# A change to a kernel

A Trainium2 kernel in Tile. Each change is traced through the code before it is run; then its result is given, and at the end why.

## The inputs

From the reference program:

~~~python
D_MODEL = 2048
BATCH = 1
SEQ = 256
DEPTH = 1
A_HEADS = 8
A_HEAD_DIM = 128
A_WIDTH = A_HEADS * A_HEAD_DIM
MOBA_BLOCK = 256
MOBA_TOPK = 3
MOBA_QBLOCK = 64
R_HEADS = 4
R_QK_DIM = 256
R_V_DIM = 512
R_QK_WIDTH = R_HEADS * R_QK_DIM
R_V_WIDTH = R_HEADS * R_V_DIM
R_CHUNK = 256
_FF_RAW = -(-8 * D_MODEL // 3)
D_FF = -(-_FF_RAW // 256) * 256
EPS = 1e-6
SEQ_ALIGN = 256
kernel_name = "moba_retention_gated_hybrid"
_drawn_inputs = setup_inputs
def setup_inputs(seed: int = 0) -> dict:
    key = jax.random.key(seed)
    ks = jax.random.split(key, 12)
    _, in_cols = _split_points()
    f32 = jnp.float32
    def w(k, shape, fan_in):
        return jax.random.normal(k, shape, f32) * (fan_in ** -0.5)
    def gain(k, shape):
        return 1.0 + 0.02 * jax.random.normal(k, shape, f32)
    return {
        "x": jax.random.normal(ks[0], (BATCH, SEQ, D_MODEL), f32),
        "w_in": w(ks[1], (DEPTH, D_MODEL, in_cols), D_MODEL),
        "w_o_attn": w(ks[2], (DEPTH, A_WIDTH, D_MODEL), A_WIDTH),
        "w_o_ret": w(ks[3], (DEPTH, R_V_WIDTH, D_MODEL), R_V_WIDTH),
        "w_out": w(ks[4], (DEPTH, D_MODEL, D_MODEL), D_MODEL),
        "q_norm": gain(ks[5], (DEPTH, A_HEAD_DIM)),
        "k_norm": gain(ks[6], (DEPTH, A_HEAD_DIM)),
        "norm_mix": gain(ks[7], (DEPTH, D_MODEL)),
        "norm_ffn": gain(ks[8], (DEPTH, D_MODEL)),
        "w_ffn_in": w(ks[9], (DEPTH, D_MODEL, 2 * D_FF), D_MODEL),
        "w_ffn_out": w(ks[10], (DEPTH, D_FF, D_MODEL), D_FF),
    }
def setup_inputs(seed=0):
    import zlib
    import numpy as np
    out = dict(_drawn_inputs(seed))
    spreads = {}
    factors = {'q_norm': 8.0, 'k_norm': 8.0, 'norm_mix': 3.675, 'norm_ffn': 4.09}
    for name, (base, spread) in spreads.items():
        noise = np.random.default_rng([zlib.crc32(name.encode()), seed]).standard_normal(out[name].shape)
        drawn = base * np.exp(spread * noise) if base else spread * noise
        out[name] = __import__('jax').numpy.asarray(drawn.astype(out[name].dtype))
    for name, factor in factors.items():
        out[name] = (out[name] * factor).astype(out[name].dtype)
    return out
~~~

## The kernel

This version passes the check below.

~~~python
import math
from contextlib import ExitStack
import concourse.bass as bass
import concourse.tile as tile
from concourse import mybir
from concourse._compat import with_exitstack
from concourse.masks import make_identity
F32 = mybir.dt.float32
F32R = mybir.dt.float32r
AF = mybir.ActivationFunctionType
ALU = mybir.AluOpType
AX = mybir.AxisListType
PSUM = bass.MemoryType.PSUM
P = 128
S = 256
NB = S // P
D = 2048
NK = D // P
NC = 512
AH, AD = 8, 128
RH, RD, RV = 4, 256, 512
FF = 5632
NJ = FF // NC
NF = FF // P
EPS = 1e-6
FAR = 1e30
LOAD_KT = 4
FIRST = 4
WARM = 9
SPLIT_KT = 2
LOAD_AHEAD = 8
SPLIT_AHEAD = 3
@with_exitstack
def hybrid_layer_kernel(ctx, tc, xt, x, w_in, w_oa, w_or, w_out, qg, kg, gm, gf, w_fi, w_fo, out):
    nc = tc.nc
    const = ctx.enter_context(tc.tile_pool(name="const", bufs=1))
    big = ctx.enter_context(tc.tile_pool(name="big", bufs=1))
    wp = ctx.enter_context(tc.tile_pool(name="wp", bufs=1))
    ep = ctx.enter_context(tc.tile_pool(name="ep", bufs=1))
    sp = ctx.enter_context(tc.tile_pool(name="sp", bufs=1))
    ps = ctx.enter_context(tc.tile_pool(name="ps", bufs=1, space=PSUM))
    count = [0]
    def nm(s):
        count[0] += 1
        return f"{s}_{count[0]}"
    def unit(dt=F32R, shape=(P, 2048)):
        return big.tile(list(shape), dt, tag="u", bufs=14, name=nm("u"))
    def pair():
        return ep.tile([P, NB, NC], F32, tag="e", bufs=6, name=nm("e"))
    def small(w):
        return sp.tile([P, w], F32, tag="s", bufs=24, name=nm("s"))
    def bank():
        return ps.tile([P, NC], F32, tag="sd", bufs=4, name=nm("sd"))
    def split(hi, lo, src, scale=None):
        if scale is None:
            nc.scalar.activation(hi, src, AF.Copy)
            nc.vector.tensor_tensor(lo, src, hi, op=ALU.subtract)
        else:
            nc.scalar.activation(hi, src, AF.Copy, scale=scale)
            nc.vector.scalar_tensor_tensor(lo, src, scale, hi, op0=ALU.mult, op1=ALU.subtract)
    def mm3(o, lhs, rhs, start=True, stop=True):
        (lh, ll), (rh, rl) = lhs, rhs
        nc.tensor.matmul(o, lh, rh, start=start, stop=False)
        nc.tensor.matmul(o, lh, rl, start=False, stop=False)
        nc.tensor.matmul(o, ll, rh, start=False, stop=stop)
    def rsqrt(a, w):
        r = small(w)
        t = small(w)
        nc.scalar.activation(r, a, AF.Sqrt)
        nc.vector.reciprocal(r, r)
        nc.vector.tensor_tensor(t, r, r, op=ALU.mult)
        nc.vector.tensor_tensor(t, t, a, op=ALU.mult)
        nc.vector.tensor_scalar(t, t, -0.5, 1.5, op0=ALU.mult, op1=ALU.add)
        nc.vector.tensor_tensor(r, r, t, op=ALU.mult)
        return r
    chunks = []
    groups = []
    def add_chunk(w, cols, kts, lhs, evac, before=None):
        ci = len(chunks)
        chunks.append(dict(w=w, cols=cols, kts=kts, lhs=lhs, evac=evac, before=before))
        j = 0
        while j < len(kts):
            n = 1 if ci == 0 and j < FIRST else SPLIT_KT
            i = j - j % LOAD_KT
            groups.append(dict(c=ci, first=(j == 0), last=(j + n >= len(kts)), load=i, off=j - i, n=n, j=j))
            j += n
    raws = {}
    def emit_load(g):
        G = groups[g]
        C = chunks[G["c"]]
        key = (G["c"], G["load"])
        if key in raws:
            return
        kts = C["kts"][G["load"]:G["load"] + LOAD_KT]
        t = wp.tile([P, LOAD_KT, NC], F32, tag="raw", bufs=3, name=nm("raw"))
        step = groups[g]["n"] if G["c"] == 0 else LOAD_KT
        for k in range(0, len(kts), step):
            kk = kts[k:k + step]
            n = len(kk)
            c0 = 0
            for a, ln in C["cols"]:
                src = C["w"][kk[0] * P:(kk[0] + n) * P, a:a + ln].rearrange("(k p) n -> p k n", p=P)
                nc.sync.dma_start(t[:, k:k + n, c0:c0 + ln], src)
                c0 += ln
            if G["c"] == 0:
                load_xt(G["load"] + k, n)
        raws[key] = t
    parts = {}
    def emit_split(g):
        G = groups[g]
        t = raws[(G["c"], G["load"])]
        hi = wp.tile([P, SPLIT_KT, NC], F32R, tag="hi", bufs=SPLIT_AHEAD + 1, name=nm("wh"))
        lo = wp.tile([P, SPLIT_KT, NC], F32R, tag="lo", bufs=SPLIT_AHEAD + 1, name=nm("wl"))
        n = G["n"]
        split(hi[:, 0:n, :], lo[:, 0:n, :], t[:, G["off"]:G["off"] + n, :])
        parts[g] = (hi, lo)
    acc = {}
    def emit_mm(g):
        G = groups[g]
        C = chunks[G["c"]]
        if G["first"]:
            acc[G["c"]] = [ps.tile([P, NC], F32, tag="pm", bufs=4, name=nm("pm")) for _ in range(NB)]
        hi, lo = parts.pop(g)
        n = G["n"]
        for b in range(NB):
            o = acc[G["c"]][b]
            bs = slice(b * P, (b + 1) * P)
            for i in range(n):
                lh, ll = C["lhs"](C["kts"][G["j"] + i])
                mm3(o, (lh[:, bs], ll[:, bs]), (hi[:, i, :], lo[:, i, :]),
                    start=G["first"] and i == 0, stop=G["last"] and i == n - 1)
    jobs = []
    now = [0]
    def later(d, fn, *a):
        count[0] += 1
        jobs.append((now[0] + d, count[0], fn, a))
    def run_jobs(upto):
        while True:
            due = [j for j in jobs if j[0] <= upto]
            if not due:
                return
            j = min(due, key=lambda j: j[:2])
            jobs.remove(j)
            j[2](*j[3])
    g_mix = const.tile([P, NK], F32, name="g_mix")
    g_ffn = const.tile([P, NK], F32, name="g_ffn")
    nc.gpsimd.dma_start(g_mix, gm)
    zero = const.tile([P, NC], mybir.dt.bfloat16, name="zero")
    nc.vector.memset(zero, 0.0)
    warm = small(4)
    nc.scalar.activation(warm, zero[:, 0:4], AF.Copy)
    wb = bank()
    for _ in range(WARM):
        nc.tensor.matmul(wb, zero[:, 0:P], zero, start=True, stop=True)
    xtv = xt.rearrange("p (k s) -> p k s", s=S)
    hT = [(unit(shape=(P, 8, S)), unit(shape=(P, 8, S))) for _ in range(2)]
    xraw = {}
    def load_xt(kt, n):
        if kt % 4 == 0:
            xraw[kt // 4] = pair().rearrange("p b (k s) -> p (b k) s", s=S)
        nc.sync.dma_start(xraw[kt // 4][:, kt % 4:kt % 4 + n, :], xtv[:, kt:kt + n, :])
    def split_xt(kt):
        h, l = hT[kt // 8]
        split(h[:, kt % 8, :], l[:, kt % 8, :], xraw[kt // 4][:, kt % 4, :], scale=g_mix[:, kt:kt + 1])
    def lhs_h(kt):
        h, l = hT[kt // 8]
        return h[:, kt % 8, :], l[:, kt % 8, :]
    ident = const.tile([P, P], F32, name="ident")
    rel = const.tile([P, 3 * P], F32, name="rel")
    dec = const.tile([P, RH, S], F32, name="dec")
    gqk = const.tile([P, 2], F32, name="gqk")
    rstd = const.tile([P, NB], F32, name="rstd")
    rstd_q = const.tile([P, NB], F32, name="rstd_q")
    rstd_n = const.tile([P, NB], F32, name="rstd_n")
    rstd_c = const.tile([P, NB], F32, name="rstd_c")
    rstd2 = const.tile([P, NB], F32, name="rstd2")
    ss = const.tile([P, NB], F32, name="ss")
    ss2 = const.tile([P, NB, 4], F32, name="ss2")
    def build_consts():
        nc.gpsimd.dma_start(g_ffn, gf)
        nc.gpsimd.dma_start(gqk[:, 0:1], qg)
        nc.gpsimd.dma_start(gqk[:, 1:2], kg)
        make_identity(nc, ident)
        nc.gpsimd.iota(rel[:, 0:P], pattern=[[-1, P]], base=0, channel_multiplier=1, allow_small_or_imprecise_dtypes=True)
        nc.gpsimd.iota(rel[:, P:3 * P], pattern=[[-1, 2 * P]], base=P, channel_multiplier=1, allow_small_or_imprecise_dtypes=True)
        nc.gpsimd.affine_select(out=rel[:, 0:P], in_=rel[:, 0:P], compare_op=ALU.is_ge, fill=FAR, base=0,
                                pattern=[[-1, P]], channel_multiplier=1)
        nc.gpsimd.affine_select(out=rel[:, P:3 * P], in_=rel[:, P:3 * P], compare_op=ALU.is_ge, fill=FAR, base=P,
                                pattern=[[-1, 2 * P]], channel_multiplier=1)
        d = pair()[:, 0, 0:S]
        nc.gpsimd.iota(d, pattern=[[1, S]], base=0, channel_multiplier=-1, allow_small_or_imprecise_dtypes=True)
        for h in range(RH):
            nc.scalar.activation(dec[:, h, :], d, AF.Exp, scale=math.log(1.0 - 2.0 ** (-5.0 - h)))
            nc.gpsimd.affine_select(out=dec[:, h, :], in_=dec[:, h, :], compare_op=ALU.is_ge, fill=0.0, base=0,
                                    pattern=[[1, S]], channel_multiplier=-1)
    xrow = {}
    def load_x():
        for b in range(NB):
            xrow[b] = unit(F32)
            nc.sync.dma_start(xrow[b], x[b * P:(b + 1) * P, :])
    def stats():
        for b in range(NB):
            t = unit(F32)
            nc.scalar.activation(t, xrow[b], AF.Square, accum_out=ss[:, b:b + 1])
        a = small(NB)
        nc.vector.tensor_scalar(a, ss, 1.0 / D, EPS, op0=ALU.mult, op1=ALU.add)
        r = rsqrt(a, NB)
        nc.vector.tensor_copy(rstd, r)
        nc.vector.tensor_scalar(rstd_q, r, AD ** -0.5, None, op0=ALU.mult)
        nc.vector.tensor_tensor(rstd_n, r, r, op=ALU.mult)
        nc.vector.tensor_scalar(rstd_c, rstd_n, RD ** -0.5, None, op0=ALU.mult)
        nc.vector.tensor_scalar(rstd_n, rstd_n, 1.0 / AD, None, op0=ALU.mult)
        xrow.clear()
        nc.gpsimd.tensor_tensor(gqk[:, 0:1], gqk[:, 0:1], gqk[:, 1:2], op=ALU.mult)
    def split4(hi, lo, src, scale, i):
        k = slice(2 * i, 2 * i + 2)
        if isinstance(scale, list):
            for j in (2 * i, 2 * i + 1):
                split(hi[:, j, :], lo[:, j, :], src[:, j, :], scale[j])
        else:
            split(hi[:, k, :], lo[:, k, :], src[:, k, :], scale)
    def transposed(d, tok, hi, lo, scale=None):
        raw = pair().rearrange("p b (k s) -> p (b k) s", s=S)
        for f in range(4):
            later(d + f, transposed_rows, tok, raw, f)
        for i in range(2):
            later(d + 4 + i, split4, hi, lo, raw, scale, i)
    def transposed_rows(tok, raw, f):
        o = raw[f * 32:(f + 1) * 32].rearrange("p k (b q t) -> p b k q t", b=NB, t=32)
        for q in range(4):
            i = tok[q * 32:(q + 1) * 32].rearrange("p b (k f) -> p b k f", f=P)
            nc.vector.transpose(o[:, :, :, q, :], i[:, :, :, f * 32:(f + 1) * 32])
    oaT = [unit(shape=(P, AH, S)) for _ in range(2)]
    def lhs_oa(kt):
        return oaT[0][:, kt, :], oaT[1][:, kt, :]
    att = {}
    def ev_qk(a, is_k):
        def f(pm):
            A = att.setdefault(a, {})
            tok = pair()
            ssq = small(NB * 4)
            for b in range(NB):
                nc.scalar.activation(tok[:, b, :], pm[b], AF.Copy)
            q2 = pair()
            nc.vector.tensor_tensor(q2, tok, tok, op=ALU.mult)
            nc.vector.tensor_reduce(ssq, q2.rearrange("p b (h d) -> p (b h) d", d=AD), axis=AX.X, op=ALU.add)
            for b in range(NB):
                nc.vector.tensor_scalar(ssq[:, b * 4:(b + 1) * 4], ssq[:, b * 4:(b + 1) * 4],
                                        rstd_n[:, b:b + 1], EPS, op0=ALU.mult, op1=ALU.add)
            r = rsqrt(ssq, NB * 4)
            rr = sp.tile([P, NB * 4], F32, tag="rr", bufs=4, name=nm("rr"))
            for b in range(NB):
                nc.vector.tensor_scalar(rr[:, b * 4:(b + 1) * 4], r[:, b * 4:(b + 1) * 4],
                                        (rstd if is_k else rstd_q)[:, b:b + 1], None, op0=ALU.mult)
            if is_k:
                t3 = tok.rearrange("p b (h d) -> p (b h) d", d=AD)
                nc.vector.tensor_tensor(t3, t3, rr.unsqueeze(2).to_broadcast([P, NB * 4, AD]), op=ALU.mult)
            else:
                A["rq"] = rr
            u = unit(shape=(P, 2, 4, S))
            A["k" if is_k else "q"] = u
            transposed(3 if is_k else 2, tok, u[:, 0], u[:, 1], gqk[:, 0:1] if is_k else None)
        return f
    def ev_va(a):
        def f(pm):
            A = att[a]
            u = unit(shape=(P, 2, NB, NC))
            for b in range(NB):
                split(u[:, 0, b, :], u[:, 1, b, :], pm[b], rstd[:, b:b + 1])
            A["v"] = u
            for h in range(4):
                later(2 + 2 * h, att_scores, a, h)
        return f
    def att_scores(a, h):
        A = att[a]
        hh = a * 4 + h
        e = pair()
        bias = e[:, 0, 0:3 * P]
        nc.gpsimd.tensor_scalar(bias, rel, -(0.5 ** (hh + 1)), None, op0=ALU.mult)
        q, k = A["q"], A["k"]
        t = bank()
        for b in range(NB):
            o = t[:, b * P:b * P + (b + 1) * P]
            mm3(o, (q[:, 0, h, b * P:(b + 1) * P], q[:, 1, h, b * P:(b + 1) * P]),
                (k[:, 0, h, 0:(b + 1) * P], k[:, 1, h, 0:(b + 1) * P]))
        p = e[:, 1, 0:3 * P]
        mx = small(2)
        sm = small(2)
        for b in range(NB):
            c = slice(b * P, b * P + (b + 1) * P)
            nc.vector.scalar_tensor_tensor(p[:, c], t[:, c], A["rq"][:, b * 4 + h:b * 4 + h + 1], bias[:, c],
                                           op0=ALU.mult, op1=ALU.add)
            nc.vector.tensor_reduce(mx[:, b:b + 1], p[:, c], axis=AX.X, op=ALU.max)
        nc.vector.tensor_scalar(mx, mx, -1.0, None, op0=ALU.mult)
        for b in range(NB):
            c = slice(b * P, b * P + (b + 1) * P)
            nc.scalar.activation(p[:, c], p[:, c], AF.Exp, bias=mx[:, b:b + 1], accum_out=sm[:, b:b + 1])
        nc.vector.reciprocal(sm, sm)
        for b in range(NB):
            c = slice(b * P, b * P + (b + 1) * P)
            nc.vector.tensor_scalar(p[:, c], p[:, c], sm[:, b:b + 1], None, op0=ALU.mult)
        later(4, att_t, a, h, p)
    def att_t(a, h, p):
        t = bank()
        for i, c in enumerate((0, 1, 2)):
            nc.tensor.transpose(t[:, i * P:(i + 1) * P], p[:, c * P:(c + 1) * P], ident)
        pt = [sp.tile([P, 3 * P], F32R, tag="pt", bufs=4, name=nm("pt")) for _ in range(2)]
        split(pt[0], pt[1], t[:, 0:3 * P])
        later(2, att_pv, a, h, pt)
    def att_pv(a, h, pt):
        v = att[a]["v"]
        hs = slice(h * AD, (h + 1) * AD)
        t = bank()
        mm3(t[:, 0:S], (v[:, 0, 0, hs], v[:, 1, 0, hs]), (pt[0][:, 0:S], pt[1][:, 0:S]), stop=False)
        mm3(t[:, P:S], (v[:, 0, 1, hs], v[:, 1, 1, hs]), (pt[0][:, S:3 * P], pt[1][:, S:3 * P]), start=False)
        hh = a * 4 + h
        split(oaT[0][:, hh, :], oaT[1][:, hh, :], t[:, 0:S])
    orT = {}
    def lhs_or(kt):
        h, l = orT[kt // 8]
        return h[:, kt % 8, :], l[:, kt % 8, :]
    ret = {}
    def ev_rqk(h):
        def f(pm):
            R = ret.setdefault(h, {})
            tok = pair()
            for b in range(NB):
                nc.scalar.activation(tok[:, b, :], pm[b], AF.Copy)
            u = unit(shape=(P, 2, 4, S))
            R["qk"] = u
            transposed(2, tok, u[:, 0], u[:, 1])
        return f
    def ev_rv(h):
        def f(pm):
            R = ret[h]
            u = unit(shape=(P, 2, NB, NC))
            for b in range(NB):
                split(u[:, 0, b, :], u[:, 1, b, :], pm[b])
            R["v"] = u
            later(1, ret_inner, h)
        return f
    def ret_inner(h):
        u = ret[h]["qk"]
        t = bank()
        for j in range(NB):
            o = t[:, 0:S] if j == 0 else t[:, S:S + P]
            for d in range(2):
                mm3(o, (u[:, 0, 2 + d, j * P:(j + 1) * P], u[:, 1, 2 + d, j * P:(j + 1) * P]),
                    (u[:, 0, d, j * P:S], u[:, 1, d, j * P:S]), start=(d == 0), stop=(d == 1))
        p = pair()[:, 0, 0:3 * P]
        for j in range(NB):
            c = slice(0, S) if j == 0 else slice(S, S + P)
            nc.vector.scalar_tensor_tensor(p[:, c], t[:, c], rstd_c[:, j:j + 1], dec[:, h, 0:S - j * P],
                                           op0=ALU.mult, op1=ALU.mult)
        pt = [sp.tile([P, 3 * P], F32R, tag="pt", bufs=4, name=nm("pt")) for _ in range(2)]
        split(pt[0], pt[1], p)
        later(2, ret_out, h, pt)
    def ret_out(h, pt):
        v = ret[h]["v"]
        y = pair()
        st = small(NB * 6)
        mv = sp.tile([P, NB, 2], F32, tag="mv", bufs=4, name=nm("mv"))
        for b in range(NB):
            t = bank()
            for j in range(b + 1):
                c = slice(b * P, (b + 1) * P) if j == 0 else slice(S, S + P)
                mm3(t, (pt[0][:, c], pt[1][:, c]), (v[:, 0, j, :], v[:, 1, j, :]), start=(j == 0), stop=(j == b))
            e = y[:, b, :]
            nc.scalar.activation(e, t, AF.Copy, scale=rstd[:, b:b + 1])
            nc.vector.bn_stats(st[:, b * 6:(b + 1) * 6], e)
            nc.vector.bn_aggr(mv[:, b, :], st[:, b * 6:(b + 1) * 6])
        va = small(NB)
        nc.vector.tensor_scalar(va, mv[:, :, 1], EPS, None, op0=ALU.add)
        r = rsqrt(va, NB)
        for b in range(NB):
            nc.vector.tensor_scalar(y[:, b, :], y[:, b, :], mv[:, b, 0:1], r[:, b:b + 1], op0=ALU.subtract, op1=ALU.mult)
        ret[h]["y"] = y
    def ev_gr(h):
        def f(pm):
            y = ret[h]["y"]
            t = pair()
            for b in range(NB):
                nc.scalar.activation(t[:, b, :], pm[b], AF.Silu, scale=rstd[:, b:b + 1])
            nc.vector.tensor_tensor(y, y, t, op=ALU.mult)
            if h % 2 == 0:
                orT[h // 2] = [unit(shape=(P, 8, S)) for _ in range(2)]
            hi, lo = orT[h // 2]
            k = slice(h % 2 * 4, h % 2 * 4 + 4)
            transposed(2, y, hi[:, k, :], lo[:, k, :])
        return f
    gates = {}
    def ev_gate(n, which):
        def f(pm):
            t = pair()
            for b in range(NB):
                nc.scalar.activation(t[:, b, :], pm[b], AF.Sigmoid, scale=rstd[:, b:b + 1])
            gates[n, which] = t
        return f
    def ev_o(n, which):
        def f(pm):
            t = gates[n, which]
            for b in range(NB):
                nc.vector.tensor_tensor(t[:, b, :], pm[b], t[:, b, :], op=ALU.mult)
            if which == "r":
                ta = gates.pop((n, "a"))
                gates.pop((n, "r"))
                nc.vector.tensor_tensor(t, t, ta, op=ALU.add)
                if n % 2 == 0:
                    mT[n // 2] = [unit(shape=(P, 8, S)) for _ in range(2)]
                hi, lo = mT[n // 2]
                k = slice(n % 2 * 4, n % 2 * 4 + 4)
                transposed(0 if n == 3 else 2, t, hi[:, k, :], lo[:, k, :])
        return f
    mT = {}
    def lhs_m(kt):
        h, l = mT[kt // 8]
        return h[:, kt % 8, :], l[:, kt % 8, :]
    x1T = {}
    x1 = {}
    def before_out():
        for i in range(2):
            x1[i] = unit(F32, (P, NB, 2 * NC))
            nc.sync.dma_start(x1[i], x[:, i * 2 * NC:(i + 1) * 2 * NC].rearrange("(b p) n -> p b n", p=P))
    def x1_cols(n):
        return x1[n // 2][:, :, n % 2 * NC:(n % 2 + 1) * NC]
    def ev_out(n):
        def f(pm):
            xc = x1_cols(n)
            t = pair()
            for b in range(NB):
                nc.vector.tensor_tensor(xc[:, b, :], pm[b], xc[:, b, :], op=ALU.add)
                nc.scalar.activation(t[:, b, :], xc[:, b, :], AF.Square, accum_out=ss2[:, b, n:n + 1])
            if n % 2 == 0:
                x1T[n // 2] = [unit(shape=(P, 8, S)) for _ in range(2)]
            hi, lo = x1T[n // 2]
            k = slice(n % 2 * 4, n % 2 * 4 + 4)
            transposed(0 if n == 3 else 2, xc, hi[:, k, :], lo[:, k, :], [g_ffn[:, n * 4 + j:n * 4 + j + 1] for j in range(4)])
            if n == 3:
                a = small(NB)
                nc.vector.tensor_reduce(a, ss2, axis=AX.X, op=ALU.add)
                nc.vector.tensor_scalar(a, a, 1.0 / D, EPS, op0=ALU.mult, op1=ALU.add)
                r = rsqrt(a, NB)
                nc.vector.tensor_copy(rstd2, r)
        return f
    def lhs_x1(kt):
        h, l = x1T[kt // 8]
        return h[:, kt % 8, :], l[:, kt % 8, :]
    hid = {}
    sil = {}
    def ev_g(j):
        def f(pm):
            t = pair()
            for b in range(NB):
                nc.scalar.activation(t[:, b, :], pm[b], AF.Silu, scale=rstd2[:, b:b + 1])
            sil[j] = t
        return f
    def ev_u(j):
        def f(pm):
            t = sil.pop(j)
            for b in range(NB):
                nc.vector.scalar_tensor_tensor(t[:, b, :], pm[b], rstd2[:, b:b + 1], t[:, b, :], op0=ALU.mult, op1=ALU.mult)
            if j % 2 == 0:
                hid[j // 2] = [unit(shape=(P, 8, S)) for _ in range(2)]
            hi, lo = hid[j // 2]
            k = slice(j % 2 * 4, j % 2 * 4 + 4)
            transposed(2, t, hi[:, k, :], lo[:, k, :])
        return f
    def lhs_hid(kt):
        h, l = hid[kt // 8]
        return h[:, kt % 8, :], l[:, kt % 8, :]
    def ev_fo(n, final):
        def f(pm):
            xc = x1_cols(n)
            t = pair() if final else xc
            for b in range(NB):
                nc.vector.tensor_tensor(t[:, b, :], pm[b], xc[:, b, :], op=ALU.add)
                if final:
                    nc.sync.dma_start(out[b * P:(b + 1) * P, n * NC:(n + 1) * NC], t[:, b, :])
        return f
    K = list(range(NK))
    one = lambda a: [(a, NC)]
    for a in range(2):
        add_chunk(w_in, one(a * NC), K, lhs_h, ev_qk(a, False))
        add_chunk(w_in, one(1024 + a * NC), K, lhs_h, ev_qk(a, True))
        add_chunk(w_in, one(2048 + a * NC), K, lhs_h, ev_va(a))
    for h in range(RH):
        add_chunk(w_in, [(3072 + h * RD, RD), (4096 + h * RD, RD)], K, lhs_h, ev_rqk(h))
        add_chunk(w_in, one(5120 + h * RV), K, lhs_h, ev_rv(h))
        add_chunk(w_in, one(7168 + h * RV), K, lhs_h, ev_gr(h))
    for n in range(4):
        add_chunk(w_in, one(9216 + n * NC), K, lhs_h, ev_gate(n, "a"))
        add_chunk(w_in, one(11264 + n * NC), K, lhs_h, ev_gate(n, "r"))
        add_chunk(w_oa, one(n * NC), list(range(AH)), lhs_oa, ev_o(n, "a"))
        add_chunk(w_or, one(n * NC), K, lhs_or, ev_o(n, "r"))
    for n in range(4):
        add_chunk(w_out, one(n * NC), K, lhs_m, ev_out(n), before=before_out if n == 0 else None)
    HALF = 6
    for j0, j1 in ((0, HALF), (HALF, NJ)):
        for j in range(j0, j1):
            add_chunk(w_fi, one(j * NC), K, lhs_x1, ev_g(j))
            add_chunk(w_fi, one(FF + j * NC), K, lhs_x1, ev_u(j))
        for n in range(4):
            add_chunk(w_fo, one(n * NC), list(range(4 * j0, 4 * j1)), lhs_hid, ev_fo(n, j1 == NJ))
    NG = len(groups)
    for g in range(NG + SPLIT_AHEAD):
        for gg in range(g, min(g + LOAD_AHEAD, NG)):
            emit_load(gg)
        if g < NG and groups[g]["c"] == 0:
            for i in range(groups[g]["n"]):
                split_xt(groups[g]["j"] + i)
        if g == 5:
            build_consts()
        if g == 7:
            load_x()
        if g == 11:
            stats()
        if g < NG:
            emit_split(g)
        m = g - SPLIT_AHEAD
        if m < 0:
            continue
        now[0] = m
        G = groups[m]
        C = chunks[G["c"]]
        if G["first"] and C["before"]:
            C["before"]()
        emit_mm(m)
        if G["last"]:
            C["evac"](acc.pop(G["c"]))
        run_jobs(m)
    assert not jobs
def kernel(x, w_in, w_o_attn, w_o_ret, w_out, q_norm, k_norm, norm_mix, norm_ffn, w_ffn_in, w_ffn_out):
    import numpy as np
    import concourse.bacc as bacc
    from concourse.bass_utils import run_bass_kernel_spmd
    c = np.ascontiguousarray
    x2 = np.asarray(x)[0]
    arrays = {
        "xt": c(x2.T.reshape(NK, P, S).transpose(1, 0, 2).reshape(P, NK * S)),
        "x": c(x2),
        "w_in": c(np.asarray(w_in)[0]),
        "w_oa": c(np.asarray(w_o_attn)[0]),
        "w_or": c(np.asarray(w_o_ret)[0]),
        "w_out": c(np.asarray(w_out)[0]),
        "qg": c(np.asarray(q_norm).reshape(AD, 1)),
        "kg": c(np.asarray(k_norm).reshape(AD, 1)),
        "gm": c(np.asarray(norm_mix).reshape(NK, P).T),
        "gf": c(np.asarray(norm_ffn).reshape(NK, P).T),
        "w_fi": c(np.asarray(w_ffn_in)[0]),
        "w_fo": c(np.asarray(w_ffn_out)[0]),
    }
    nc = bacc.Bacc("TRN2", target_bir_lowering=False, num_devices=1)
    args = [nc.dram_tensor(f"in_{k}", a.shape, mybir.dt.from_np(a.dtype), kind="ExternalInput").ap()
            for k, a in arrays.items()]
    args.append(nc.dram_tensor("out_0", (S, D), F32, kind="ExternalOutput").ap())
    with tile.TileContext(nc) as tc:
        hybrid_layer_kernel(tc, *args)
    r = run_bass_kernel_spmd(nc, [{f"in_{k}": a for k, a in arrays.items()}], core_ids=[0])
    return r.results[0]["out_0"].reshape(1, S, D)
~~~

## The check

Each version is built for the chip and then run in the instruction-level simulator with its race detector on. The run must end, and the outputs must be finite and agree with the reference within bounds. A version can fail by a data race, a semaphore race, a deadlock, NaN or inf, wrong values, a read of memory that it has not written, or a refusal by the build. The simulator fills memory that was never written with NaN and refuses most reads of bytes that still belong to an earlier tile. Tile gives a tile its slot at its first write; tiles of one tag take their slots in the order in which the code first writes them, while other ready work may be reordered; a deadlock over slots is found when the kernel is built. The race detector takes semaphore waits and drains, with what follows from them, as order. Queue order serves between TensorE's matmuls and transposes, except in the row-tile case below; on another engine it does not order a compute instruction's write after an earlier compute instruction's read, whatever the distance. It also counts as data races, when nothing orders them, two engines on one PSUM bank and 32-partition quadrant, reads included; two matmuls from different row tiles of one tiling mode into one bank and quadrant; and two Pool instructions in which different Q7 cores both read or both write the same 16 partitions, the cores being counted from each operand's start partition. A wait on an engine's compute instruction covers its earlier compute instructions. Most reads of SBUF or PSUM bytes last written under another tensor's name are refused, padding included.

## Change 1, to the kernel above

~~~diff
--- before.py
+++ after.py
@@ -25,6 +25,8 @@
 EPS = 1e-6
 FAR = 1e30
 LOAD_KT = 4
+PARTS = (3, 3, 3, 2)
+PLAIN = (1, 3, 5, 7, 9)
 FIRST = 4
 WARM = 9
 SPLIT_KT = 2
@@ -38,6 +40,8 @@
     wp = ctx.enter_context(tc.tile_pool(name="wp", bufs=1))
     ep = ctx.enter_context(tc.tile_pool(name="ep", bufs=1))
     sp = ctx.enter_context(tc.tile_pool(name="sp", bufs=1))
+    att_scope = ExitStack()
+    at = att_scope.enter_context(tc.tile_pool(name="at", bufs=1))
     ps = ctx.enter_context(tc.tile_pool(name="ps", bufs=1, space=PSUM))
     count = [0]
     def nm(s):
@@ -46,7 +50,7 @@
     def unit(dt=F32R, shape=(P, 2048)):
         return big.tile(list(shape), dt, tag="u", bufs=14, name=nm("u"))
     def pair():
-        return ep.tile([P, NB, NC], F32, tag="e", bufs=6, name=nm("e"))
+        return ep.tile([P, NB, NC], F32, tag="e", bufs=5, name=nm("e"))
     def small(w):
         return sp.tile([P, w], F32, tag="s", bufs=24, name=nm("s"))
     def bank():
@@ -73,62 +77,136 @@
         nc.vector.tensor_scalar(t, t, -0.5, 1.5, op0=ALU.mult, op1=ALU.add)
         nc.vector.tensor_tensor(r, r, t, op=ALU.mult)
         return r
-    chunks = []
     groups = []
-    def add_chunk(w, cols, kts, lhs, evac, before=None):
-        ci = len(chunks)
-        chunks.append(dict(w=w, cols=cols, kts=kts, lhs=lhs, evac=evac, before=before))
+    raws = {}
+    def raw_tile(key):
+        raws[key] = wp.tile([P, LOAD_KT, NC], F32, tag="raw", bufs=3, name=nm("raw"))
+        return raws[key]
+    def wparts():
+        return [wp.tile([P, SPLIT_KT, NC], F32R, tag=x, bufs=SPLIT_AHEAD + 1, name=nm("w" + x)) for x in ("hi", "lo")]
+    def rows(w, kts, a, ln):
+        return w[kts[0] * P:(kts[0] + len(kts)) * P, a:a + ln].rearrange("(k p) n -> p k n", p=P)
+    def plain(w, cols, kts, lhs, evac, before=None):
+        ci = nm("c")
+        st = {}
+        begin = not groups
+        out_groups = []
+        def load(i):
+            if (ci, i) in raws:
+                return
+            t = raw_tile((ci, i))
+            step = 1 if begin and i < FIRST else SPLIT_KT if begin else LOAD_KT
+            n_all = len(kts[i:i + LOAD_KT])
+            for k in range(0, n_all, step):
+                kk = kts[i + k:i + min(k + step, n_all)]
+                c0 = 0
+                for a, ln in cols:
+                    nc.sync.dma_start(t[:, k:k + len(kk), c0:c0 + ln], rows(w, kk, a, ln))
+                    c0 += ln
+                if begin:
+                    load_xt(kk[0], len(kk))
+        def split_(j, n):
+            if begin:
+                for k in range(n):
+                    split_xt(j + k)
+            hi, lo = st[j] = wparts()
+            o = j % LOAD_KT
+            split(hi[:, 0:n, :], lo[:, 0:n, :], raws[ci, j - o][:, o:o + n, :])
+        def mm(j, n):
+            if j == 0:
+                if before:
+                    before()
+                st["acc"] = [ps.tile([P, NC], F32, tag="pm", bufs=4, name=nm("pm")) for _ in range(NB)]
+            hi, lo = st.pop(j)
+            for b in range(NB):
+                bs = slice(b * P, (b + 1) * P)
+                for i in range(n):
+                    lh, ll = lhs(kts[j + i])
+                    mm3(st["acc"][b], (lh[:, bs], ll[:, bs]), (hi[:, i, :], lo[:, i, :]),
+                        start=j + i == 0, stop=j + i == len(kts) - 1)
+            if j + n == len(kts):
+                evac(st.pop("acc"))
         j = 0
         while j < len(kts):
-            n = 1 if ci == 0 and j < FIRST else SPLIT_KT
-            i = j - j % LOAD_KT
-            groups.append(dict(c=ci, first=(j == 0), last=(j + n >= len(kts)), load=i, off=j - i, n=n, j=j))
+            n = 1 if begin and j < FIRST else SPLIT_KT
+            out_groups.append((lambda i=j - j % LOAD_KT: load(i), lambda j=j, n=n: split_(j, n), lambda j=j, n=n: mm(j, n)))
             j += n
-    raws = {}
-    def emit_load(g):
-        G = groups[g]
-        C = chunks[G["c"]]
-        key = (G["c"], G["load"])
-        if key in raws:
-            return
-        kts = C["kts"][G["load"]:G["load"] + LOAD_KT]
-        t = wp.tile([P, LOAD_KT, NC], F32, tag="raw", bufs=3, name=nm("raw"))
-        step = groups[g]["n"] if G["c"] == 0 else LOAD_KT
-        for k in range(0, len(kts), step):
-            kk = kts[k:k + step]
-            n = len(kk)
-            c0 = 0
-            for a, ln in C["cols"]:
-                src = C["w"][kk[0] * P:(kk[0] + n) * P, a:a + ln].rearrange("(k p) n -> p k n", p=P)
-                nc.sync.dma_start(t[:, k:k + n, c0:c0 + ln], src)
-                c0 += ln
-            if G["c"] == 0:
-                load_xt(G["load"] + k, n)
-        raws[key] = t
-    parts = {}
-    def emit_split(g):
-        G = groups[g]
-        t = raws[(G["c"], G["load"])]
-        hi = wp.tile([P, SPLIT_KT, NC], F32R, tag="hi", bufs=SPLIT_AHEAD + 1, name=nm("wh"))
-        lo = wp.tile([P, SPLIT_KT, NC], F32R, tag="lo", bufs=SPLIT_AHEAD + 1, name=nm("wl"))
-        n = G["n"]
-        split(hi[:, 0:n, :], lo[:, 0:n, :], t[:, G["off"]:G["off"] + n, :])
-        parts[g] = (hi, lo)
-    acc = {}
-    def emit_mm(g):
-        G = groups[g]
-        C = chunks[G["c"]]
-        if G["first"]:
-            acc[G["c"]] = [ps.tile([P, NC], F32, tag="pm", bufs=4, name=nm("pm")) for _ in range(NB)]
-        hi, lo = parts.pop(g)
-        n = G["n"]
-        for b in range(NB):
-            o = acc[G["c"]][b]
-            bs = slice(b * P, (b + 1) * P)
-            for i in range(n):
-                lh, ll = C["lhs"](C["kts"][G["j"] + i])
-                mm3(o, (lh[:, bs], ll[:, bs]), (hi[:, i, :], lo[:, i, :]),
-                    start=G["first"] and i == 0, stop=G["last"] and i == n - 1)
+        return out_groups
+    def strassen(w, ca, cb, evac):
+        ci = nm("c")
+        st = {}
+        k1 = lambda kk: kk // 2 * 4 + kk % 2
+        out_groups = []
+        def sd():
+            return ps.tile([P, NC], F32, tag="sd", bufs=4, name=nm("sd"))
+        def pm():
+            return ps.tile([P, NC], F32, tag="pm", bufs=4, name=nm("pm"))
+        def first_load(i):
+            if (ci, i) in raws:
+                return
+            t = raw_tile((ci, i))
+            for n in range(2):
+                nc.sync.dma_start(t[:, 2 * n:2 * n + 2, :], rows(w, [k1(4 * i + 2 * n), 0], ca, NC))
+        def first_split(i, n):
+            hi, lo = st["f", i, n] = wparts()
+            split(hi, lo, raws[ci, i][:, 2 * n:2 * n + 2, :])
+        def first_mm(i, n):
+            if i == 0 and n == 0:
+                st["X"] = pm()
+            hi, lo = st.pop(("f", i, n))
+            for k in range(2):
+                kk = 4 * i + 2 * n + k
+                mm3(st["X"], lhs_s("A11", kk), (hi[:, k, :], lo[:, k, :]), start=kk == 0, stop=kk == NK // 2 - 1)
+            if i == 1 and n == 1:
+                st["c"] = pair()
+                nc.scalar.activation(st["c"][:, 0, :], st["X"], AF.Copy)
+        def load(kk):
+            if (ci, "m", kk) in raws:
+                return
+            t = raw_tile((ci, "m", kk))
+            for slots, c in ((slice(0, 4, 3), ca), (slice(1, 3), cb)):
+                r = k1(kk) * P
+                nc.sync.dma_start(t[:, slots, :], w[r:r + 3 * P, c:c + NC].rearrange("(k p) n -> p k n", p=P)[:, 0:3:2, :])
+        def split_(kk, g):
+            t = raws[ci, "m", kk]
+            hi, lo = st[kk, g] = wparts()
+            if g == 0:
+                nc.vector.tensor_tensor(t[:, 0:2, :], t[:, 0:3:2, :], t[:, 1:2, :].to_broadcast([P, 2, NC]), op=ALU.add)
+                split(hi, lo, t[:, 2:4, :])
+            elif g == 1:
+                split(hi, lo, t[:, 0:2, :])
+                nc.vector.tensor_tensor(t[:, 0, :], t[:, 0, :], t[:, 2, :], op=ALU.add)
+                nc.vector.tensor_tensor(t[:, 1, :], t[:, 0, :], t[:, 3, :], op=ALU.add)
+            else:
+                split(hi, lo, t[:, 0:2, :])
+        def mm(kk, g):
+            if kk == 0 and g == 0:
+                for x in "YTWZ":
+                    st[x] = sd()
+                st["V"] = pm()
+            hi, lo = st.pop((kk, g))
+            todo = ((("S4", "T"), ("A12", "Y")), (("S1", "W"), ("S3", "V")), (("S2", "X"), ("A22", "Z")))[g]
+            for i, (a, x) in enumerate(todo):
+                mm3(st[x], lhs_s(a, kk), (hi[:, i, :], lo[:, i, :]), start=kk == 0 and x != "X", stop=kk == NK // 2 - 1)
+            if kk == NK // 2 - 1 and g == 2:
+                evac(st)
+        for i in range(2):
+            for n in range(2):
+                out_groups.append((lambda i=i: first_load(i), lambda i=i, n=n: first_split(i, n), lambda i=i, n=n: first_mm(i, n)))
+        for kk in range(NK // 2):
+            for g in range(3):
+                out_groups.append((lambda kk=kk: load(kk), lambda kk=kk, g=g: split_(kk, g), lambda kk=kk, g=g: mm(kk, g)))
+        return out_groups
+    def mixed(a, b, tail):
+        r = []
+        k = 0
+        b, end = b[:len(b) - tail], b[len(b) - tail:]
+        for i, g in enumerate(a):
+            r.append(g)
+            while k < len(b) and (k + 1) * len(a) <= (i + 1) * len(b):
+                r.append(b[k])
+                k += 1
+        return r + b[k:] + end
     jobs = []
     now = [0]
     def later(d, fn, *a):
@@ -165,9 +243,9 @@
     def lhs_h(kt):
         h, l = hT[kt // 8]
         return h[:, kt % 8, :], l[:, kt % 8, :]
-    ident = const.tile([P, P], F32, name="ident")
-    rel = const.tile([P, 3 * P], F32, name="rel")
-    dec = const.tile([P, RH, S], F32, name="dec")
+    ident = at.tile([P, P], F32, name="ident")
+    rel = at.tile([P, 3 * P], F32, name="rel")
+    dec = at.tile([P, RH, S], F32, name="dec")
     gqk = const.tile([P, 2], F32, name="gqk")
     rstd = const.tile([P, NB], F32, name="rstd")
     rstd_q = const.tile([P, NB], F32, name="rstd_q")
@@ -219,12 +297,26 @@
                 split(hi[:, j, :], lo[:, j, :], src[:, j, :], scale[j])
         else:
             split(hi[:, k, :], lo[:, k, :], src[:, k, :], scale)
-    def transposed(d, tok, hi, lo, scale=None):
+    def transposed(d, tok, hi, lo, scale=None, sums=None):
         raw = pair().rearrange("p b (k s) -> p (b k) s", s=S)
         for f in range(4):
             later(d + f, transposed_rows, tok, raw, f)
+        if sums is not None:
+            later(d + 4, sum_forms, raw, scale, *sums)
+            scale = None
         for i in range(2):
             later(d + 4 + i, split4, hi, lo, raw, scale, i)
+    def sum_forms(raw, scale, hi, lo):
+        for k in range(4):
+            nc.scalar.activation(raw[:, k, :], raw[:, k, :], AF.Copy, scale=scale[k])
+        f = pair().rearrange("p b (f k s) -> p (b f) k s", f=2, s=P)
+        a11, a21 = raw[:, 0:2, 0:P], raw[:, 0:2, P:S]
+        a12, a22 = raw[:, 2:4, 0:P], raw[:, 2:4, P:S]
+        nc.vector.tensor_tensor(f[:, 0], a21, a22, op=ALU.subtract)
+        nc.vector.tensor_tensor(f[:, 2], a11, a21, op=ALU.subtract)
+        nc.vector.tensor_tensor(f[:, 1], f[:, 0], a11, op=ALU.subtract)
+        nc.vector.tensor_tensor(f[:, 3], f[:, 1], a12, op=ALU.add)
+        split(hi, lo, f)
     def transposed_rows(tok, raw, f):
         o = raw[f * 32:(f + 1) * 32].rearrange("p k (b q t) -> p b k q t", b=NB, t=32)
         for q in range(4):
@@ -304,7 +396,7 @@
         t = bank()
         for i, c in enumerate((0, 1, 2)):
             nc.tensor.transpose(t[:, i * P:(i + 1) * P], p[:, c * P:(c + 1) * P], ident)
-        pt = [sp.tile([P, 3 * P], F32R, tag="pt", bufs=4, name=nm("pt")) for _ in range(2)]
+        pt = [at.tile([P, 3 * P], F32R, tag="pt", bufs=4, name=nm("pt")) for _ in range(2)]
         split(pt[0], pt[1], t[:, 0:3 * P])
         later(2, att_pv, a, h, pt)
     def att_pv(a, h, pt):
@@ -352,7 +444,7 @@
             c = slice(0, S) if j == 0 else slice(S, S + P)
             nc.vector.scalar_tensor_tensor(p[:, c], t[:, c], rstd_c[:, j:j + 1], dec[:, h, 0:S - j * P],
                                            op0=ALU.mult, op1=ALU.mult)
-        pt = [sp.tile([P, 3 * P], F32R, tag="pt", bufs=4, name=nm("pt")) for _ in range(2)]
+        pt = [at.tile([P, 3 * P], F32R, tag="pt", bufs=4, name=nm("pt")) for _ in range(2)]
         split(pt[0], pt[1], p)
         later(2, ret_out, h, pt)
     def ret_out(h, pt):
@@ -434,7 +526,10 @@
                 x1T[n // 2] = [unit(shape=(P, 8, S)) for _ in range(2)]
             hi, lo = x1T[n // 2]
             k = slice(n % 2 * 4, n % 2 * 4 + 4)
-            transposed(0 if n == 3 else 2, xc, hi[:, k, :], lo[:, k, :], [g_ffn[:, n * 4 + j:n * 4 + j + 1] for j in range(4)])
+            if n % 2 == 0:
+                sT[n // 2] = [unit(shape=(P, 2, 4, 2, P)) for _ in range(2)]
+            transposed(0 if n == 3 else 2, xc, hi[:, k, :], lo[:, k, :], [g_ffn[:, n * 4 + j:n * 4 + j + 1] for j in range(4)],
+                       sums=[t[:, n % 2] for t in sT[n // 2]])
             if n == 3:
                 a = small(NB)
                 nc.vector.tensor_reduce(a, ss2, axis=AX.X, op=ALU.add)
@@ -445,7 +540,14 @@
     def lhs_x1(kt):
         h, l = x1T[kt // 8]
         return h[:, kt % 8, :], l[:, kt % 8, :]
+    sT = {}
+    def lhs_s(which, kk):
+        if which[0] == "S":
+            return [t[:, kk // 2 % 2, int(which[1]) - 1, kk % 2, :] for t in sT[kk // 4]]
+        b, h = int(which[1]) - 1, int(which[2]) - 1
+        return [t[:, b * P:(b + 1) * P] for t in lhs_x1(kk // 2 * 4 + 2 * h + kk % 2)]
     hid = {}
+    extra = []
     sil = {}
     def ev_g(j):
         def f(pm):
@@ -459,15 +561,34 @@
             t = sil.pop(j)
             for b in range(NB):
                 nc.vector.scalar_tensor_tensor(t[:, b, :], pm[b], rstd2[:, b:b + 1], t[:, b, :], op0=ALU.mult, op1=ALU.mult)
-            if j % 2 == 0:
-                hid[j // 2] = [unit(shape=(P, 8, S)) for _ in range(2)]
-            hi, lo = hid[j // 2]
-            k = slice(j % 2 * 4, j % 2 * 4 + 4)
-            transposed(2, t, hi[:, k, :], lo[:, k, :])
+            hidden(j, t)
+        return f
+    def hidden(j, t):
+        if j % 3 == 2:
+            hid[j] = extra[0].tile([P, 2, 4, S], F32R, tag="h", bufs=2, name=nm("h"))
+        else:
+            hid[j] = unit(shape=(P, 2, 4, S))
+        transposed(2, t, hid[j][:, 0], hid[j][:, 1])
+    def ev_gu(j):
+        def f(st):
+            c = st["c"]
+            sl = pair()
+            h = pair()
+            nc.scalar.activation(c[:, 1, :], st["X"], AF.Copy)
+            nc.vector.tensor_tensor(sl[:, 0, :], st["Y"], c[:, 0, :], op=ALU.add)
+            nc.scalar.activation(sl[:, 0, :], sl[:, 0, :], AF.Silu, scale=rstd2[:, 0:1])
+            nc.vector.tensor_tensor(h[:, 1, :], st["V"], c[:, 1, :], op=ALU.add)
+            nc.vector.tensor_tensor(c[:, 1, :], st["W"], c[:, 1, :], op=ALU.subtract)
+            nc.vector.tensor_tensor(sl[:, 1, :], st["Z"], h[:, 1, :], op=ALU.add)
+            nc.scalar.activation(sl[:, 1, :], sl[:, 1, :], AF.Silu, scale=rstd2[:, 1:2])
+            nc.vector.tensor_tensor(h[:, 0, :], st["T"], c[:, 1, :], op=ALU.add)
+            nc.vector.tensor_tensor(h[:, 1, :], st["W"], h[:, 1, :], op=ALU.subtract)
+            for b in range(NB):
+                nc.vector.scalar_tensor_tensor(h[:, b, :], h[:, b, :], rstd2[:, b:b + 1], sl[:, b, :], op0=ALU.mult, op1=ALU.mult)
+            hidden(j, h)
         return f
     def lhs_hid(kt):
-        h, l = hid[kt // 8]
-        return h[:, kt % 8, :], l[:, kt % 8, :]
+        return hid[kt // 4][:, 0, kt % 4, :], hid[kt // 4][:, 1, kt % 4, :]
     def ev_fo(n, final):
         def f(pm):
             xc = x1_cols(n)
@@ -480,34 +601,39 @@
     K = list(range(NK))
     one = lambda a: [(a, NC)]
     for a in range(2):
-        add_chunk(w_in, one(a * NC), K, lhs_h, ev_qk(a, False))
-        add_chunk(w_in, one(1024 + a * NC), K, lhs_h, ev_qk(a, True))
-        add_chunk(w_in, one(2048 + a * NC), K, lhs_h, ev_va(a))
+        groups += plain(w_in, one(a * NC), K, lhs_h, ev_qk(a, False))
+        groups += plain(w_in, one(1024 + a * NC), K, lhs_h, ev_qk(a, True))
+        groups += plain(w_in, one(2048 + a * NC), K, lhs_h, ev_va(a))
     for h in range(RH):
-        add_chunk(w_in, [(3072 + h * RD, RD), (4096 + h * RD, RD)], K, lhs_h, ev_rqk(h))
-        add_chunk(w_in, one(5120 + h * RV), K, lhs_h, ev_rv(h))
-        add_chunk(w_in, one(7168 + h * RV), K, lhs_h, ev_gr(h))
+        groups += plain(w_in, [(3072 + h * RD, RD), (4096 + h * RD, RD)], K, lhs_h, ev_rqk(h))
+        groups += plain(w_in, one(5120 + h * RV), K, lhs_h, ev_rv(h))
+        groups += plain(w_in, one(7168 + h * RV), K, lhs_h, ev_gr(h))
     for n in range(4):
-        add_chunk(w_in, one(9216 + n * NC), K, lhs_h, ev_gate(n, "a"))
-        add_chunk(w_in, one(11264 + n * NC), K, lhs_h, ev_gate(n, "r"))
-        add_chunk(w_oa, one(n * NC), list(range(AH)), lhs_oa, ev_o(n, "a"))
-        add_chunk(w_or, one(n * NC), K, lhs_or, ev_o(n, "r"))
+        groups += plain(w_in, one(9216 + n * NC), K, lhs_h, ev_gate(n, "a"))
+        groups += plain(w_in, one(11264 + n * NC), K, lhs_h, ev_gate(n, "r"))
+        groups += plain(w_oa, one(n * NC), list(range(AH)), lhs_oa, ev_o(n, "a"))
+        groups += plain(w_or, one(n * NC), K, lhs_or, ev_o(n, "r"))
     for n in range(4):
-        add_chunk(w_out, one(n * NC), K, lhs_m, ev_out(n), before=before_out if n == 0 else None)
-    HALF = 6
-    for j0, j1 in ((0, HALF), (HALF, NJ)):
-        for j in range(j0, j1):
-            add_chunk(w_fi, one(j * NC), K, lhs_x1, ev_g(j))
-            add_chunk(w_fi, one(FF + j * NC), K, lhs_x1, ev_u(j))
+        groups += plain(w_out, one(n * NC), K, lhs_m, ev_out(n), before=before_out if n == 0 else None)
+    n_mix = len(groups)
+    j0 = 0
+    fo = []
+    for p in PARTS + (0,):
+        heavy, light = [], []
+        for j in range(j0, j0 + p):
+            if j in PLAIN:
+                light += plain(w_fi, one(j * NC), K, lhs_x1, ev_g(j)) + plain(w_fi, one(FF + j * NC), K, lhs_x1, ev_u(j))
+            else:
+                heavy += strassen(w_fi, j * NC, FF + j * NC, ev_gu(j))
+        groups += mixed(heavy, light + fo, 8 if j0 + p == NJ and p else 0)
+        fo = []
         for n in range(4):
-            add_chunk(w_fo, one(n * NC), list(range(4 * j0, 4 * j1)), lhs_hid, ev_fo(n, j1 == NJ))
+            fo += plain(w_fo, one(n * NC), list(range(4 * j0, 4 * (j0 + p))), lhs_hid, ev_fo(n, j0 + p == NJ))
+        j0 += p
     NG = len(groups)
     for g in range(NG + SPLIT_AHEAD):
         for gg in range(g, min(g + LOAD_AHEAD, NG)):
-            emit_load(gg)
-        if g < NG and groups[g]["c"] == 0:
-            for i in range(groups[g]["n"]):
-                split_xt(groups[g]["j"] + i)
+            groups[gg][0]()
         if g == 5:
             build_consts()
         if g == 7:
@@ -515,18 +641,15 @@
         if g == 11:
             stats()
         if g < NG:
-            emit_split(g)
+            groups[g][1]()
         m = g - SPLIT_AHEAD
         if m < 0:
             continue
         now[0] = m
-        G = groups[m]
-        C = chunks[G["c"]]
-        if G["first"] and C["before"]:
-            C["before"]()
-        emit_mm(m)
-        if G["last"]:
-            C["evac"](acc.pop(G["c"]))
+        if m == n_mix - 8:
+            att_scope.close()
+            extra.append(ctx.enter_context(tc.tile_pool(name="extra", bufs=1)))
+        groups[m][2]()
         run_jobs(m)
     assert not jobs
 def kernel(x, w_in, w_o_attn, w_o_ret, w_out, q_norm, k_norm, norm_mix, norm_ffn, w_ffn_in, w_ffn_out):
~~~

### Trace

1. The diff, in order.
 - Constants `PARTS`, `PLAIN`.
 - A new SBUF pool `at` with its own scope. It takes over `ident`, `rel`, `dec` and the `pt` tag.
 - Tag `e` drops from 6 to 5 bufs.
 - The chunk machinery becomes closures: `plain` and `strassen` return (load, split, mm) triples, and `mixed` interleaves two lists.
 - `transposed` gains `sums`. `sum_forms` scales `raw` in place and writes four combinations into an `sT` unit.
 - `ev_out` adds the `sT` units, and `lhs_s` indexes them.
 - `hidden` places `hid[j]` in a unit, or in tag `h` (2 bufs) of the new pool `extra`.
 - `ev_gu` combines six PSUM banks.
 - The driver calls the triples, closes `at` and opens `extra` at `m == n_mix - 8`.

2. Space, in bytes per partition. Units 14*8192 = 114688; `raw` 24576; `hi` and `lo` 32768; `e` 5*4096 = 20480; `sp` about 1.8 KB; `const` about 1.5 KB. `at` holds 512 + 1536 + 4096 + 4*1536 = 12288. `extra` holds 2*8192 = 16384, which is 4096 more than `at`, and `e` gave up 4096. The peak therefore equals the earlier total, about 212.2 KB against about 208 KiB. Every user of `at` (attention, retention) is traced long before the last `w_out` chunk, so closing it there strands nothing.

3. The product algebra. k-half 1 is `k1(kk) = kk//2*4 + kk%2`, and half 2 is two tiles later. Slots 0,3 take B11,B21 from `ca`; slots 1,2 take B12,B22 from `cb`. The in-place add makes slot 0 = B11+B12 and slot 1 = B22+B12. In its second row, each element of slot 1 is read as it is replaced, so no later element needs an overwritten value. The split at `g == 0` takes B22 and B21, matching `(("S4", "T"), ("A12", "Y"))`.
 With S1=A21-A22, S2=S1-A11, S3=A11-A21, S4=S2+A12:
 - X+V = A21B11 - A22(B11+B12+B22), and adding Z gives C21.
 - W-X+T = A11B12+A12B22 = C12.
 - W-(X+V) = A21B12+A22B22 = C22.
 - Y + A11B11 = C11.
 The order in `ev_gu` keeps `h[:, 1, :]` = V+X and forms it before `c[:, 1, :]` is overwritten. The algebra holds.

4. PSUM. `X` and `V` use two `pm` banks and a plain chunk's `acc` uses the other two; `Y,T,W,Z` use the four `sd` banks. X is read after its eighth pair of tiles and then continued with `start=False`. The Trainium skill states that hardware allows a synchronised mid-group read and that `last_mm` has no effect, so on hardware the bits remain set and S2 accumulates. Each VectorE instruction in `ev_gu` takes at most one PSUM tensor. On hardware this holds.

5. Unit slots. During `w_out`: `mT` 4, `x1` 2, `x1T` 4, `sT` 4, exactly 14. Afterwards the four freed slots serve `hid` 0,1,3,4; then 6,7 reuse 0,1 after part 0's `fo`, which sits wholly inside part 1. Tag `h`: j = 2,5, then 8 after 2 is consumed. No cycle appears.

6. Tag `e` with 5 slots. In attention, at v+8 the live ones are three `e` tiles and `tok`. In part 0, after `ev_gu(0)`: `h`, `sil`, `raw` and the new `c`, four in all. At `ev_gu(2)`: `c`, `sil`, `sl`, `h`. Later parts peak no higher. No deadlock is visible.

7. When is `x1T` complete relative to its new first reads? Let m0 = n_mix - 1 be the last `w_out` group. There `evac` runs `ev_out(3)` with `now[0]` = m0 and calls `transposed(0 if n == 3 else 2, ...)` with d = 0. The due groups are:
 - `transposed_rows` at m0 to m0+3;
 - `later(d + 4, sum_forms, ...)` at m0+4;
 - `later(d + 4 + i, split4, ...)` at m0+4 for i = 0 and m0+5 for i = 1.
 `split4` with i = 0 writes lanes 4 and 5 of `x1T[1]`, because `k = slice(4, 8)` for n = 3. These lanes are kt 12 and 13.

8. The readers. Part 0 has heavy j = 0 and 2 (2*28 = 56 groups) and light j = 1 (16 groups). `mixed` inserts a light group only when `(k + 1) * 56 <= (i + 1) * 16`, so the first comes after i = 3. Heavy groups 0 to 3 are therefore m0+1 to m0+4, with nothing between them.
 - m0+1: `first_mm(0, 0)`, kk 0,1, kt 0,1.
 - m0+2: kk 2,3, kt 4,5.
 - m0+3: kk 4,5, kt 8,9. These come from `ev_out(2)` at m0-8 with d = 2, whose splits are at m0-2 and m0-1, so they are written.
 - m0+4: `first_mm(1, 1)`, kk 6,7. `lhs_s("A11", 6)` gives b = 0, h = 0 and `lhs_x1(12)`, then 13.

9. Is the write emitted before that read at m0+4? The driver runs `groups[m][2]()` and only then `run_jobs(m)`. At m = m0+4 the matmuls on `x1T[1]` lanes 4 and 5 are emitted first, and `split4` (i = 0) follows from `run_jobs`. Tile derives dependencies from traced order, so these matmuls are ordered before the write as a read followed by a write, not after it. In the old code the groups walked kt in order, so kt 12 was the seventh FFN group, m0+7, after both splits. The new k order brings it to the fourth group, one group too early.

10. What do those bytes hold? `x1T[1]` hi and lo got their slots at the first write, from n = 2 into lanes 0 to 3. Lanes 4 to 7 have no write under this tile's name yet. By then the 14 slots have passed through hT, attention, retention and gate tiles, so the bytes belong to an earlier unit. The simulator refuses that read. No other job writes lanes 4 and 5 earlier.

11. Remaining readers. kk = 6 of the main loop, the first to need `sT` for n = 3, comes far later than m0+4. `hid[10]` is split by 7 groups after its evacuation, while its last `fo` chunks wait behind 8 tail groups. In plain chunk j = 1, kt 12 comes long after. Only step 9's read is early.

12. Weighing. Space, slots and algebra close, and so does the count of banks. The early read of `x1T[1]` lanes 4 and 5 is fixed by traced order and so occurs on every schedule. The forecast is a refused read of bytes that this tile has not written, met at the first Strassen product.

Verdict before the run: it reads memory that it has not written, or goes out of bounds (chance of passing: 6 in 100).

### Result

The version read memory that it had not written, or went out of bounds.

~~~text
RuntimeError: Attempt to read data for sbuf tensor u_1229_6227 (id: 921) accessed memory that's potentially conflicting with
  - u_677_3113 (line 51, id: 474)
~~~

## Why change 1 failed

Another version passed the same check. Against the failing version (the hunks that bear on the fault; 3 others are left out):

~~~diff
--- before.py
+++ after.py
@@ -197,10 +198,10 @@
             for g in range(3):
                 out_groups.append((lambda kk=kk: load(kk), lambda kk=kk, g=g: split_(kk, g), lambda kk=kk, g=g: mm(kk, g)))
         return out_groups
-    def mixed(a, b, tail):
-        r = []
+    def mixed(a, b, lead, tail):
+        r = b[:lead]
         k = 0
-        b, end = b[:len(b) - tail], b[len(b) - tail:]
+        b, end = b[lead:len(b) - tail], b[len(b) - tail:]
         for i, g in enumerate(a):
             r.append(g)
             while k < len(b) and (k + 1) * len(a) <= (i + 1) * len(b):
@@ -625,7 +626,7 @@
                 light += plain(w_fi, one(j * NC), K, lhs_x1, ev_g(j)) + plain(w_fi, one(FF + j * NC), K, lhs_x1, ev_u(j))
             else:
                 heavy += strassen(w_fi, j * NC, FF + j * NC, ev_gu(j))
-        groups += mixed(heavy, light + fo, 8 if j0 + p == NJ and p else 0)
+        groups += mixed(heavy, light + fo, 8 if j0 == 0 else 0, 8 if j0 + p == NJ and p else 0)
         fo = []
         for n in range(4):
             fo += plain(w_fo, one(n * NC), list(range(4 * j0, 4 * (j0 + p))), lhs_hid, ev_fo(n, j0 + p == NJ))
~~~

Let m0 be the last `w_out` group. `ev_out(3)` runs there with `transposed(0 if n == 3 else 2, ...)`, so `later(d + 4 + i, split4, ...)` writes `x1T[1]` lanes 4 and 5 (kt 12, 13) in `run_jobs` at m0+4, and lanes 6 and 7 at m0+5. In part 0, `mixed` puts four heavy groups first. The fourth, `first_mm(1, 1)` at m0+4, takes kk 6 and 7. `k1` maps these to kt 12 and 13, and `lhs_s("A11", kk)` reads them. The driver calls `groups[m][2]()` before `run_jobs(m)`, so the read is traced before its only write. Tile orders by traced accesses, so the write comes after. The check's rule, a refused read of bytes that belong to an earlier tile, produces the message. `nm` and `later` share one counter, and counting their calls up to `ev_out(2)` gives 1229 to the hi tile of `x1T[1]`; `u_677_3113` is an earlier unit.

The repair `r = b[:lead]` with `8 if j0 == 0 else 0` puts the first plain chunk of j = 1 in front. That chunk reads kt 12 at m0+7, and `first_mm(1, 1)` moves to m0+12, both after the splits. This is a cure, not a silencing. A chip would be harmed too: by the code, the matmul would take stale bytes as its operand (not run).

The trace in hindsight. The forecast was right. Step 9 decided it, setting `groups[m][2]()` against `run_jobs(m)` at m0+4; steps 7 and 8 recount correctly. Step 10 is false in a detail: the slots did not pass through "gate tiles", since `ev_gate` takes `pair()`, tag `e`, not a unit. The conflict with another `u` name settles that the bytes still carried an earlier unit, and a run that reached this read had finished building, so no slot deadlock was found by Tile. The message does not say which lane. Restarting on X with `start=False` (step 4) was not settled, as the run stopped earlier.

To carry over. When a change reorders the k tiles of a consumer fed by delayed jobs, compare, group by group, the first read of each lane with the group whose jobs write it, counting that a group's matmuls are traced before its jobs.
